# A change to a kernel

A Trainium2 kernel in raw Bass. Each change is traced through the code before it is run; then its result is given, and at the end why.

## The inputs

From the reference program:

~~~python
D_MODEL = 2048
BATCH = 1
SEQ = 512
DEPTH = 1
CHUNK = 64
N_MEM = 256
RMS_EPS = 1e-5
NEG_INF = -1e30
A_HEAD_DIM = 64
A_WIDTH = D_MODEL // 4
A_HEADS = A_WIDTH // A_HEAD_DIM
A_PREV_CHUNKS = 8
A_MAX_REL = 128
B_HEAD_DIM = 64
B_WIDTH = D_MODEL // 2
B_HEADS = B_WIDTH // B_HEAD_DIM
B_LORA_W = 64
B_LORA_A = 64
B_LORA_V = 32
B_LORA_G = 160
B_GN_EPS = 64e-5
C_HEAD_DIM = 64
C_WIDTH = D_MODEL // 4
C_HEADS = C_WIDTH // C_HEAD_DIM
C_KV_HEADS = 2
C_KV_WIDTH = C_KV_HEADS * C_HEAD_DIM
C_WINDOW = 128
C_PREV_CHUNKS = C_WINDOW // CHUNK - 1
T5_BUCKETS = 32
T5_MAX_DIST = 128
MIX_WIDTH = A_WIDTH + B_WIDTH + C_WIDTH
X_HEADS = 4
X_HEAD_DIM = 128
X_WIDTH = X_HEADS * X_HEAD_DIM
D_FF = 4 * D_MODEL
B_SHIFT_SIZES = (B_WIDTH, B_WIDTH, B_WIDTH, B_LORA_W, B_LORA_A, B_LORA_G)
B_SHIFT_WIDTH = sum(B_SHIFT_SIZES)
B_SHIFT_SPLITS = [int(i) for i in np.cumsum(B_SHIFT_SIZES)[:-1]]
B_OFF = 3 * A_WIDTH
C_OFF = B_OFF + B_SHIFT_WIDTH
~~~

The reference program's inputs, by name, type and shape:

~~~text
x: float32 [1, 512, 2048]
mem: float32 [1, 256, 2048]
norm_mix: float32 [1, 2048]
w_in: float32 [1, 2048, 5664]
w_vres_down: float32 [0, 2048, 32]
w_out: float32 [1, 2048, 2048]
a_rel_bias: float32 [1, 257, 8]
rwkv_mu: float32 [1, 3360]
rwkv_mu_vres: float32 [0, 32]
rwkv_w0: float32 [1, 1024]
rwkv_w_up: float32 [1, 64, 1024]
rwkv_a0: float32 [1, 1024]
rwkv_a_up: float32 [1, 64, 1024]
rwkv_v0: float32 [0, 1024]
rwkv_v_up: float32 [0, 32, 1024]
rwkv_g_up: float32 [1, 160, 1024]
rwkv_k_k: float32 [1, 1024]
rwkv_k_a: float32 [1, 1024]
rwkv_r_k: float32 [1, 16, 64]
rwkv_ln_w: float32 [1, 1024]
rwkv_ln_b: float32 [1, 1024]
c_sinks: float32 [1, 8]
t5_bias: float32 [32, 8]
norm_x: float32 [1, 2048]
norm_mem: float32 [1, 2048]
x_wq: float32 [1, 2048, 512]
x_wk: float32 [1, 2048, 512]
x_wv: float32 [1, 2048, 512]
x_wo: float32 [1, 512, 2048]
norm_mlp: float32 [1, 2048]
mlp_w1: float32 [1, 2048, 8192]
mlp_w2: float32 [1, 8192, 2048]
norm_final: float32 [2048]
~~~

## The kernel

This version passes the check below. Parts that the changes do not touch are left out, as marked.

~~~python
from contextlib import ExitStack
import numpy as np
import concourse.bass as bass
from concourse import mybir
F32 = mybir.dt.float32
F32R = mybir.dt.float32r
ALU = mybir.AluOpType
ACT = mybir.ActivationFunctionType
P = 128
SEQ, D, N_MEM, D_FF = 512, 2048, 256, 8192
TT = SEQ // P
KT = D // P
# ... lines 13 to 18 left out
UNITS = 8
RAW = 4
LORA_W, PAIR_W, REST_W = 288, 384, 512
SPL_IN, SPL = 3, 2
SPLIT_W = max(SPL_IN * 2 * PAIR_W, SPL * 2 * REST_W)
# ... lines 24 to 26 left out
G_IN = G_A + A_TILES // 3
G_XK, G_XV = G_IN, G_IN + 1
G_WR, G_WA = G_IN + 2, G_IN + 4
G_XQ, G_XO, G_MLP = G_IN + 6, G_IN + 7, G_IN + 8
# ... lines 31 to 33 left out
FT = D_FF // MLP_CHUNKS // P
FOLD = 7
RMS_EPS, GN_EPS = 1e-5, 64e-5
LOGW = float(np.exp(-0.5))
MASKED = -1e30
# ... lines 39 to 44 stand in the diff
B = 32
def hybrid_layer(nc, x, x_turned, mem_turned, gains, w_lora, w_pairs, w_rest, w_down, pair_prm, fin_prm, gup_tail, lora_mu,
                 a_line, c_line, sinks, norm_final, out):
    top = ExitStack()
    with top:
        def alloc(stack):
            return lambda name, shape, dt=F32: stack.enter_context(nc.sbuf_tensor(name, shape, dt))
# ... lines 52 to 54 left out
        act_hi = sb("act_hi", [P, KT, SEQ], F32R)
        act_lo = sb("act_lo", [P, KT, SEQ], F32R)
        w_raw = sb("w_raw", [P, RAW, 2 * REST_W])
        w_hi = sb("w_hi", [P, SPLIT_W], F32R)
        w_lo = sb("w_lo", [P, SPLIT_W], F32R)
        ident = sb("ident", [P, P])
# ... lines 61 to 64 left out
        rms = sb("rms", [P, 8])
        rq = sb("rq", [P, 8, TT])
        ps = top.enter_context(nc.psum_tensor("ps", [P, 8, 512], F32))
# ... lines 68 to 126 left out
        mid_hi = s3("mid_hi", [P, 8, SEQ], F32R)
        mid_lo = s3("mid_lo", [P, 8, SEQ], F32R)
# ... lines 129 to 133 left out
        xk_t, xv_t = s3("xk_t", [P, 4, N_MEM]), s3("xv_t", [P, 4, N_MEM])
# ... lines 135 to 145 left out
        xq_t = s6("xq_t", [P, 4, SEQ])
        xv_tok = s6("xv_tok", [P, 2, 512])
        x_zero = s6("x_zero", [P, N_MEM])
        x_s, x_p, x_pT = s6("x_s", [P, 2, N_MEM]), s6("x_p", [P, 4, N_MEM]), s6("x_pT", [P, 2, N_MEM])
# ... lines 150 to 174 left out
        HALF = (slice(0, L), slice(L, P))
# ... lines 176 to 184 left out
        def bank(b):
            return ps[:, b, :]
# ... lines 187 to 198 left out
        def in_slot(buf, n):
            first = n % SPL_IN * 2 * PAIR_W
            return buf[:, first:first + width_of("lora" if n < UNITS else "pair")]
        def rest_slot(buf, u):
            return buf[:, u % SPL * 2 * REST_W:(u % SPL + 1) * 2 * REST_W]
# ... lines 204 to 212 left out
        S_XK, S_XV, S_WR, S_WA, S_XQ, S_XO, S_MLP = 0, 1, 2, 6, 10, 11, 15
        RWKV_KT = list(range(4, 12))
        ATT_KT = [0, 1, 2, 3, 12, 13, 14, 15]
        def tiles_of(buf):
            return lambda kt: buf[:, kt, :]
        def cross_in(act, mid):
            def tile(kt):
                if kt < 8:
# ... lines 221 to 227 stand in the diff
        A11, A12, A21, A22, S1, S2, S4 = range(7)
        M1, M2, M6, M5 = (A11, B11, True, 0, 0), (A12, B21, True, 0, 0), (S2, BT, False, 0, 1), (S1, B11, True, 1, 1)
        M7, M3, M4 = (A21, B12, False, 1, 1), (S4, B22, False, 0, 1), (A22, B21, False, 1, 0)
        PRODUCTS = ((M1, M2, M6, M5, M7, M3, M4), (M1, M2, M6, M5, M7, M4, M3))
# ... lines 232 to 239 left out
        def low_of(a):
            return (first_lo, 0) if a == A11 else (sum_lo, a)
        def quarter(buf, slot):
            return buf[:, slot, :, :].rearrange("p k n -> p (k n)")
# ... lines 244 to 250 stand in the diff
        def a_window(i):
            return 0, P * (i + 1)
        def c_window(i):
            return (0, P) if i == 0 else (P * (i - 1), 2 * P)
# ... lines 255 to 266 left out
        def _(sp):
            def unit(n_wait, slot, dst_w, src):
                if n_wait is not None:
                    sp.wait_ge(s["w_split"], n_wait)
# ... lines 271 to 324 left out
            sp.wait_ge(s["w_used"], UNITS * G_MLP)
# ... lines 326 to 339 left out
            sp.wait_ge(s["out_stored"], 16 * TT)
        @block.gpsimd
        def _(pool):
# ... lines 343 to 352 left out
            pool.sem_inc(s["zeroed"], 1)
# ... lines 354 to 470 left out
        def _(act):
            def copy(dst, src, scale=1.0):
                return nc.scalar.activation(dst, src, ACT.Copy, scale=scale)
            def hi(slot, landed, dst, used):
                act.wait_ge(w_landed[slot], 16 * landed)
                if used is not None:
                    act.wait_ge(s["w_used"], used)
                copy(dst, w_raw[:, slot, 0:dst.shape[-1]]).then_inc(s["w_hi_done"], 1)
            def hi_in(n):
                hi(n % RAW, n // RAW + 1, in_slot(w_hi, n), n - SPL_IN + 1 if n >= SPL_IN else None)
            def hi_next(g, u, last=False):
                g, u = (g, u + 1) if u + 1 < UNITS else (g + 1, 0)
                if not last:
                    hi(u % RAW, 2 * g + u // RAW + 1, rest_slot(w_hi, u), UNITS * g + u - SPL + 1)
# ... lines 485 to 487 left out
            def root(k, tiles):
                act.sem_inc(s["ssq_act"], 1)
                act.wait_ge(s["ms_ready"], k - 1)
                nc.scalar.activation(rms[:, 4:4 + tiles], rms[:, 0:tiles], ACT.Sqrt).then_inc(s["rms_sqrt"], 1)
            def load_tables(func):
                nc.scalar.activation(tiny[:, :], ident[:, 0:1], func)
                act.drain()
            def set_squares(sidx, nb):
                junk = relu_t if sidx < S_MLP else b_raw
                for t in range(TT):
                    act.wait_ge(s["bank_evac"], 4 * sidx + t + 1)
                    square_sum(t, nb, h[:, t, nb * 512:(nb + 1) * 512], junk[:, t % 2, 0:SEQ])
            def gained_hi(kt, gidx, dst, src):
                copy(dst[:, kt, :], src[:, kt, :], scale=gain[:, gidx, kt:kt + 1]).then_inc(s["norm_hi"], 1)
# ... lines 502 to 505 left out
            def squared(j, kt, dst, src):
                if kt >= 4:
                    act.wait_ge(s["sum_ready"], KT * j + kt - 3)
                nc.scalar.activation(dst[:, kt % 4, :], src[:, kt, :], ACT.Square).then_inc(s["sq_ready"], 1)
            def row_root(j, row):
                act.wait_ge(s["row_mean"], j + 1)
                nc.scalar.activation(row, row, ACT.Sqrt).then_inc(s["row_root"], 1)
            def turned_hi(k, nb, gidx, tile):
                for kt in range(4 * nb, 4 * nb + 4):
                    act.wait_ge(s["tr_mm"], KT * (k - 2) + kt + 1)
                    copy(tile(kt), bank(turn_bank(k, kt)), scale=gain[:, gidx, kt:kt + 1]).then_inc(s["norm_hi"], 1)
            act.wait_ge(s["zeroed"], 1)
# ... lines 518 to 527 left out
            def position(p, g):
# ... lines 529 to 553 left out
                if p == 3 and elem:
                    act.wait_ge(s["vtok_mm"], q + 1)
                    copy(v_tok[par][:, :], bank(3)).then_inc(s["vtok_ev"], 1)
                if p == 4 and elem:
                    act.wait_ge(s["cum_ready"], q + 1)
                    nc.scalar.activation(g_pad[:, :, 1:1 + L], chunks(cs), ACT.Exp, scale=-LOGW).then_inc(s["g_ready"], 1)
                    nc.scalar.activation(g_inv[:, :], cs[:, :], ACT.Exp, scale=LOGW).then_inc(s["g_ready"], 1)
                if p == 5 and fin:
                    act.wait_ge(s["gate_mm"], f + 1)
                    copy(gs[:, :], bank(5)).then_inc(s["gate_ev"], 1)
                if p == 6 and elem:
                    act.wait_ge(s["ss_max"], q + 1)
                    nc.scalar.activation(pad[1][:, 1:1 + SEQ], pad[1][:, 1:1 + SEQ], ACT.Sqrt).then_inc(s["ss_sqrt"], 1)
                if p == 7 and fin:
                    act.wait_ge(s["var_eps"], f + 1)
                    nc.scalar.activation(ysq[:, :], ysq[:, :], ACT.Sqrt).then_inc(s["var_sqrt"], 1)
                if p == 7 and elem:
                    load_tables(ACT.Exp)
                if p == 9 and elem:
                    act.wait_ge(s["ktok_mm"], q + 1)
                    copy(k_tok[par][:, :], bank(3)).then_inc(s["ktok_ev"], 1)
                if p == 13 and elem:
                    act.wait_ge(s["btok_mm"], q + 1)
                    copy(b_tok[par][:, :], bank(3)).then_inc(s["btok_ev"], 1)
                if p == 22 and elem:
                    act.wait_ge(s["turned"], T_PER_PAIR * (q + 1))
                    for k in range(4):
                        rows, first = block_rows(k), k % 2 * B
# ... lines 582 to 588 left out
            for g in range(G_IN):
                _, (c, chain), (f, fin) = stages(g)
                if fin:
# ... lines 592 to 594 left out
                    copy(yc[:, :], bank(7)).then_inc(s["y_ev"], 1)
                for u in range(UNITS):
# ... lines 597 to 610 left out
                    if chain:
                        act.wait_ge(s["z_mm"], NC * c + u + 1)
                        copy(z_s[:, :], ps[:, 6, 0:L]).then_inc(s["z_ev"], 1)
                    position(3 * u, g)
                    if chain:
                        act.wait_ge(s["u_mm"], NC * c + u + 1)
                        copy(u_s[:, :], ps[:, 6, L:2 * L]).then_inc(s["u_ev"], 1)
# ... lines 618 to 620 left out
            def att_turned(n, half):
# ... lines 622 to 625 left out
                copy(att_pT[:, half, 0:keys], ps[:, 6, 0:keys]).then_inc(s["pT_ev"], 1)
# ... lines 627 to 635 left out
            def att_step(st):
# ... lines 637 to 642 left out
                if n >= 0 and n % 4 == 3:
                    t = n // 4
                    act.wait_ge(s["o_mm"], n + 1)
                    copy(act_hi[:, t if t < 4 else t + 8, :], bank(7)).then_inc(s["o_hi"], 1)
            act.wait_ge(s["sink_in"], 16)
            for g in range(G_XK, G_XQ):
                for u in range(UNITS):
# ... lines 650 to 653 left out
                    if v < TT:
                        act.wait_ge(s["vt_mm"], v + 1)
                        copy(vt[:, v, :], ps[:, 6:8, :].rearrange("p a b -> p (a b)")[:, 0:640]).then_inc(s["vt_ev"], 1)
                    if 4 <= v < 4 + PAIRS:
                        act.wait_ge(s["y_landed"], 16 * PAIRS)
                        copy(act_hi[:, v, :], y_in[:, v - 4, :]).then_inc(s["y_hi"], 1)
                    for st in att_steps(v) if g < G_WA else ():
                        att_step(st)
                    if g >= G_WA and u % 4 == 0 and v > UNITS * (G_WA - G_XK):
                        nb = (v - UNITS * (G_WA - G_XK)) // 4 - 1
# ... lines 664 to 683 stand in the diff
                    if n >= 4:
                        act.wait_ge(s["xpT_mm"], n - 3)
                    nc.scalar.activation(x_p[:, n % 4, :], x_s[:, n % 2, :], ACT.Exp, bias=x_c[:, n % 4, 1:2],
                                         scale=rq[:, 0, n % 4:n % 4 + 1],
                                         accum_out=x_c[:, n % 4, 2:3]).then_inc(s["xp_exp"], 1)
                n = st - 2
                if 0 <= n < 16:
# ... lines 691 to 703 stand in the diff
                    turned_hi(3, u // 2 - 1, 3, tiles_of(act_hi))
            def up_hi(c, u):
                g = G_MLP + c
                hi(u % RAW, 2 * g + u // RAW + 1, rest_slot(w_hi, u), UNITS * g + u - SPL + 1)
            def op_hi(c, n):
# ... lines 709 to 715 left out
                copy(b_hi[:, n % 2, :], b_raw[:, b, :]).then_inc(s["op_hi"], 1)
            def mid_squares(c, last=False):
# ... lines 718 to 725 left out
                if last:
                    act.wait_ge(s["raw_done"], 4 * c + 2)
                    copy(quarter(sum_hi, A21), quarter(sums, A21)).then_inc(s["mh_done"], 1)
# ... lines 729 to 733 left out
            def sum_his(c):
                for i, a in ((2, S2), (1, S1), (3, A21), (4, S4)):
                    act.wait_ge(s["s_ready"], 4 * c + i)
                    copy(quarter(sum_hi, a), quarter(sums, a)).then_inc(s["mh_done"], 1)
# ... lines 738 to 763 left out
            for u in range(UNITS):
                if u + 2 < UNITS - 1:
                    up_hi(MLP_CHUNKS, u + 2)
                if u == UNITS - 4:
                    act.wait_ge(w_landed[3], 16 * (2 * G_LAST + 2))
                    act.wait_ge(s["op_used"], op_used_at(MLP_CHUNKS - 2, 13))
                    copy(b_hi[:, 0, :], w_raw[:, 3, :]).then_inc(s["w_hi_done"], 1)
# ... lines 771 to 774 left out
            for t in range(TT):
                act.wait_ge(s["bank_evac"], 4 * (S_MLP + 3) + t + 1)
# ... lines 777 to 779 left out
                nc.scalar.activation(rms[:, 4 + t:5 + t], rms[:, t:t + 1], ACT.Sqrt).then_inc(s["rms_sqrt"], 1)
                act.wait_ge(s["last_root"], t + 1)
                copy(h[:, t, 0:3 * 512], h[:, t, 0:3 * 512], scale=rms[:, t:t + 1]).then_inc(s["out_scaled"], 1)
        @block.vector
        def _(dve):
            V = nc.vector
            def lo(n, slot, dst, high):
                dve.wait_ge(s["w_hi_done"], n + 1)
                V.tensor_tensor(dst, w_raw[:, slot, 0:dst.shape[-1]], high.bitcast(F32),
                                ALU.subtract).then_inc(s["w_split"], 1)
            def lo_in(n):
                lo(n, n % RAW, in_slot(w_lo, n), in_slot(w_hi, n))
            def lo_next(g, u, last=False):
                g, u = (g, u + 1) if u + 1 < UNITS else (g + 1, 0)
                if not last:
                    lo(UNITS * g + u, u % RAW, rest_slot(w_lo, u), rest_slot(w_hi, u))
# ... lines 796 to 799 left out
            def inverse_rms(k, tiles, parts):
                dve.wait_ge(s["ssq_act"], k - 1)
                V.tensor_reduce(rms[:, 0:tiles], ssq[:, 0:tiles, 0:parts], axis=mybir.AxisListType.X, op=ALU.add)
                dve.drain()
                V.tensor_scalar(rms[:, 0:tiles], rms[:, 0:tiles], 1.0 / D, RMS_EPS, ALU.mult, ALU.add).then_inc(s["ms_ready"], 1)
                dve.wait_ge(s["rms_sqrt"], k - 1)
                V.reciprocal(rms[:, 0:tiles], rms[:, 4:4 + tiles])
                dve.drain()
            def summed(j, kt, total, sq):
                dve.wait_ge(s["sq_ready"], KT * j + kt + 1)
                if kt == 0:
                    V.tensor_copy(total, sq[:, 0, :]).then_inc(s["sum_ready"], 1)
                else:
                    dve.wait_ge(s["sum_ready"], KT * j + kt)
# ... lines 814 to 820 left out
            def gained_lo(k, kt, gidx, dst_hi, dst_lo, src):
                dve.wait_ge(s["norm_hi"], KT * k + kt + 1)
                V.scalar_tensor_tensor(dst_lo[:, kt, :], src[:, kt, :], gain[:, gidx, kt:kt + 1],
                                       dst_hi[:, kt, :].bitcast(F32), ALU.mult, ALU.subtract).then_inc(s["norm_lo"], 1)
# ... lines 825 to 828 left out
            def turned_lo(k, nb, gidx, tile_hi, tile_lo):
                for kt in range(4 * nb, 4 * nb + 4):
                    dve.wait_ge(s["norm_hi"], KT * k + kt + 1)
                    V.scalar_tensor_tensor(tile_lo(kt), bank(turn_bank(k, kt)), gain[:, gidx, kt:kt + 1],
                                           tile_hi(kt).bitcast(F32), ALU.mult, ALU.subtract).then_inc(s["norm_lo"], 1)
            dve.wait_ge(s["gain_in"], 16)
            dve.wait_ge(s["zeroed"], 1)
# ... lines 836 to 854 left out
            def position(p, g):
# ... lines 856 to 885 left out
                if p == 5 and elem:
                    dve.wait_ge(s["ss_mm"], q + 1)
                    V.tensor_scalar(T2, bank(4), 1e-24, None, ALU.max).then_inc(s["ss_max"], 1)
                if p == 5 and fin:
                    dve.wait_ge(s["var_mm"], f + 1)
                    V.tensor_scalar(ysq[:, :], bank(3), GN_EPS, None, ALU.add).then_inc(s["var_eps"], 1)
# ... lines 892 to 918 left out
                if p == 10 and elem:
# ... lines 920 to 922 left out
                    V.tensor_tensor(bonv[q % 3][:, :], bank(5), vv[:, :], ALU.mult).then_inc(s["bon_ev"], 1)
# ... lines 924 to 958 left out
            def evacuate(g, m):
                if m < 2:
                    dve.wait_ge(s["in_done"], 2 * g + m + 1)
                else:
                    dve.wait_ge(s["w_used"], UNITS * (g + 1))
# ... lines 964 to 1067 left out
            def add_set(units, par, nb, seams=None):
                if seams is None:
                    dve.wait_ge(s["w_used"], units)
                for t in range(TT):
                    if seams is not None and t < 3:
                        dve.wait_ge(s["seam"], seams + t + 1)
                    elif seams is not None:
                        dve.wait_ge(s["w_used"], units)
                    dst = h[:, t, nb * 512:(nb + 1) * 512]
                    V.tensor_tensor(dst, dst, bank(4 * par + t), ALU.add).then_inc(s["bank_evac"], 1)
            def scaled_by_row(units, dst):
                dve.wait_ge(s["w_used"], units)
# ... lines 1080 to 1089 stand in the diff
                    v = UNITS * (g - G_XK) + u
                    todo = att_steps(v) if g < G_WA else []
                    for st in todo:
# ... lines 1093 to 1098 stand in the diff
                        lo_next(g, u)
                    if v == 2:
                        row_mean(1, mem_row, 5, N_MEM)
                        inverse_row(1, mem_row)
                    if 4 <= v < 4 + PAIRS:
                        dve.wait_ge(s["y_hi"], v - 3)
                        V.tensor_tensor(act_lo[:, v, :], y_in[:, v - 4, :], act_hi[:, v, :].bitcast(F32),
                                        ALU.subtract).then_inc(s["y_lo"], 1)
                    if g < G_WR and u == UNITS - 1:
# ... lines 1108 to 1130 stand in the diff
                    if n >= 2:
                        dve.wait_ge(s["xp_exp"], n - 1)
                    V.tensor_tensor_reduce(out=x_s[:, n % 2, :], in0=ps[:, n % 2, 0:N_MEM], in1=x_zero[:, :],
                                           scale=1.0, scalar=-3e38, op0=ALU.add, op1=ALU.max,
                                           accum_out=x_c[:, n % 4, 0:1]).then_inc(s["xs_max"], 1)
                    dve.wait_ge(s["xs_max"], n + 1)
                    V.tensor_scalar(x_c[:, n % 4, 1:2], x_c[:, n % 4, 0:1], rq[:, 0, n % 4:n % 4 + 1], -1.0,
                                    ALU.mult, ALU.mult).then_inc(s["xs_neg"], 1)
                n = st - 1
                if 0 <= n < 16:
                    dve.wait_ge(s["xp_exp"], n + 1)
                    V.reciprocal(x_c[:, n % 4, 0:1], x_c[:, n % 4, 2:3])
                    dve.drain()
                    V.tensor_scalar(x_p[:, n % 4, :], x_p[:, n % 4, :], x_c[:, n % 4, 0:1], None,
                                    ALU.mult).then_inc(s["xp_ready"], 1)
# ... lines 1146 to 1155 stand in the diff
                    add_set(UNITS * G_XO + u + 1, (S_XO + u // 2) % 2, u // 2)
            def up_lo(c, u):
                lo(UNITS * (G_MLP + c) + u, u % RAW, rest_slot(w_lo, u), rest_slot(w_hi, u))
            def op_lo(c, n):
                dve.wait_ge(s["op_hi"], 14 * c + n + 1)
# ... lines 1161 to 1189 left out
            def op_add(c, n):
# ... lines 1191 to 1194 left out
                for t in range(2):
                    dst = h[:, 2 * i + t, cols]
                    V.tensor_tensor(dst, dst, bank(2 * SET_OF[n] + t), ALU.add).then_inc(s["op_evac"], 1)
            def rectified(c, m):
                if m < 3:
                    dve.wait_ge(s["f_done"], 3 * c + m + 1)
                else:
                    dve.wait_ge(s["w_used"], UNITS * (G_MLP + c + 1))
# ... lines 1203 to 1250 left out
            for u in range(UNITS):
# ... lines 1252 to 1254 left out
                if u == 2:
# ... lines 1256 to 1258 left out
                    last.then_inc(s["rq_ready"], 1)
                if u == 5:
                    dve.wait_ge(s["row_mm"], 3)
                    V.tensor_copy(inv_row, bank(0)).then_inc(s["op_evac"], 2)
# ... lines 1263 to 1270 left out
            for u in range(UNITS):
# ... lines 1272 to 1275 left out
                nb = u // 2
                if u % 2 == 0 and u:
                    dve.wait_ge(s["gout_in"], 16)
                    dve.wait_ge(s["squares_done"], nb)
# ... lines 1280 to 1284 left out
            def finish(t):
# ... lines 1286 to 1289 left out
                V.tensor_scalar(rms[:, one], rms[:, one], 1.0 / D, RMS_EPS, ALU.mult, ALU.add).then_inc(s["ms_ready"], 1)
                dve.wait_ge(s["rms_sqrt"], t + 3)
                V.reciprocal(rms[:, one], rms[:, 4 + t:5 + t]).then_inc(s["last_root"], 1)
# ... lines 1293 to 1295 left out
            for t in range(TT):
                dve.wait_ge(s["last_done"], t + 1)
                dst = h[:, t, 3 * 512:]
                V.tensor_tensor(dst, dst, bank(4 * ((S_MLP + 3) % 2) + t), ALU.add).then_inc(s["bank_evac"], 1)
                if t:
                    finish(t - 1)
            finish(TT - 1)
        @block.tensor
        def _(pe):
            mm = nc.tensor.matmul
            def split_mm(dst, a_hi, a_lo, b_hi, b_lo, start, stop, again=False):
                mm(dst, a_hi, b_hi, start=start, stop=False, skip_group_check=again)
                mm(dst, a_hi, b_lo, start=False, stop=False, skip_group_check=again)
                return mm(dst, a_lo, b_hi, start=False, stop=stop, skip_group_check=again)
            def row_of_sums(j, total, b, n):
                pe.wait_ge(s["ones_set"], 1)
                pe.wait_ge(s["sum_ready"], KT * (j + 1))
# ... lines 1313 to 1318 stand in the diff
                last.then_inc(s["tr_mm"], 1)
            def both(dst, lhsT, rhs, start, stop):
                for hf in HALF:
                    last = mm(dst[hf], lhsT[hf], rhs[hf], start=start, stop=stop)
# ... lines 1323 to 1331 left out
            def diagonal_grams(b, lhsT, rhs):
                for c in range(NC):
                    for k in (0, 2, 1, 3):
                        hf, cols = HALF[k // 2], block_cols(c, k)
# ... lines 1336 to 1365 left out
            def position(p, g):
# ... lines 1367 to 1370 left out
                if p == 0 and elem:
# ... lines 1372 to 1376 left out
                    mm(bank(4), prm[0:L, N_PRM:], lora[0:L, 0, :], start=True, stop=True).then_inc(s["zw_mm"], 1)
                    mm(bank(5), prm[L:P, N_PRM:], lora[L:P, 0, :], start=True, stop=True).then_inc(s["za_mm"], 1)
# ... lines 1379 to 1383 left out
                if p == 4 and elem:
                    pe.wait_ge(s["sq_k"], q + 1)
                    pe.wait_ge(s["zw_ev"], q + 1)
                    mm(bank(4), ones2[:, :], T1, start=True, stop=True).then_inc(s["ss_mm"], 1)
                if p == 5 and fin:
# ... lines 1389 to 1394 left out
                    mm(bank(3), mean2[:, :], ysq[:, :], start=True, stop=True).then_inc(s["var_mm"], 1)
                    pe.wait_ge(s["fprm_in"], 32 * (f + 1))
                    mm(bank(5), fprm[:, 2:2 + P], lora[:, 1, :], start=True, stop=False)
                    mm(bank(5), gup2[96:P, :], lora[96:P, 2, :], start=False, stop=True).then_inc(s["gate_mm"], 1)
                if p == 8 and elem:
# ... lines 1400 to 1403 left out
                    mm(bank(5), ones2[:, :], T1, start=True, stop=True).then_inc(s["bon_mm"], 1)
# ... lines 1405 to 1480 left out
            for g in range(G_IN):
                _, (c, chain), _ = stages(g)
                cols = (0, P, 160) if g == 0 else (0, P, 2 * P)
                for u in range(UNITS):
                    pe.wait_ge(s["w_split"], UNITS * g + u + 1)
                    wh = in_slot(w_hi, UNITS * g + u).rearrange("p (c n) -> p c n", c=2)
                    wl = in_slot(w_lo, UNITS * g + u).rearrange("p (c n) -> p c n", c=2)
# ... lines 1488 to 1490 left out
                    if g == 0:
                        pe.wait_ge(s["norm_lo"], 2 * u + 2 if u else 1)
                    for third in range(3):
# ... lines 1494 to 1500 left out
                        for k, m in combos[2 * third:2 * third + 2]:
                            kt = 2 * u + k
                            if g == 0 and kt == 1:
                                pe.wait_ge(s["norm_lo"], 2)
# ... lines 1505 to 1511 left out
                    last.then_inc(s["w_used"], 1)
            v_src = [att_pT[:, 0, :]] + [pad[i][:, 1:1 + SEQ] for i in range(3)] + [att_pT[:, 1, :]]
            def v_tiles(kb):
                if kb:
                    pe.wait_ge(s["vt_ev"], kb)
# ... lines 1517 to 1520 left out
            def att_scores(n):
                kind, t, i, key0, keys = unit_of(n)
                if n == 0:
                    pe.wait_ge(s["vt_ev"], TT)
# ... lines 1525 to 1541 left out
            def att_out(n):
# ... lines 1543 to 1546 left out
                nb = keys // P
# ... lines 1548 to 1560 left out
            def rest_unit(n, u, stationary, a_hi, a_lo, kts, cols, par, first, last_kt, reused, side=None, turned_out=None,
                          by_bank=False):
                pe.wait_ge(s["w_split"], n + 1)
                wh = rest_slot(w_hi, u).rearrange("p (c n) -> p c n", c=2)
                wl = rest_slot(w_lo, u).rearrange("p (c n) -> p c n", c=2)
                combos = [(k, m) for m in range(4) for k in range(2)] if by_bank else [(k, m) for k in range(2) for m in range(4)]
                for i, (k, m) in enumerate(combos):
                    kt = kts[k]
                    if side is not None:
                        side(i)
                    mp = slice(m * P, (m + 1) * P)
                    if kt == first and reused is not None:
                        pe.wait_ge(s["bank_evac"], 4 * reused + m + 1)
                    if kt == first and turned_out is not None:
                        pe.wait_ge(s["norm_lo"], turned_out + m + 1)
                    start, stop = kt == first, kt == last_kt
                    if stationary == "w":
                        last = split_mm(ps[:, 4 * par + m, 0:cols], wh[:, k, mp], wl[:, k, mp],
                                        a_hi(kt), a_lo(kt), start, stop)
                    else:
                        last = split_mm(bank(4 * par + m), a_hi(kt)[:, mp], a_lo(kt)[:, mp], wh[:, k, :], wl[:, k, :],
                                        start, stop)
                    if by_bank and stop and m < 3:
                        last.then_inc(s["seam"], 1)
                last.then_inc(s["w_used"], 1)
            pe.wait_ge(s["norm_lo"], 2 * KT)
# ... lines 1587 to 1589 left out
            for g in range(G_XK, G_XQ):
                for u in range(UNITS):
                    v = UNITS * (g - G_XK) + u
                    todo = att_steps(v) if g < G_WA else []
                    turned_nb = (v - UNITS * (G_WA - G_XK)) // 4 - 1 if g >= G_WA and u % 4 == 1 else -1
                    def side(i):
                        if v == 0 and i < 3:
                            pe.wait_ge(s["in_evac"], 3 * (G_IN - 1) + i + 1)
                        if v == 2 and i == 0:
                            row_of_sums(1, mem_sum, 5, N_MEM)
                        if v < TT and i == 4:
                            v_tiles(v)
                        if turned_nb >= 0 and i % 2 == 0:
                            turn_h(2, 4 * turned_nb + i // 2)
                        if len(todo) == 1 and i % 2 == 1:
                            att_part(todo[0], i // 2)
                        elif len(todo) == 2:
                            att_part(todo[i // 4], i % 4)
                    n = UNITS * g + u
                    if g < G_WR:
                        rest_unit(n, u, "w", tiles_of(mem_hi), tiles_of(mem_lo), (2 * u, 2 * u + 1), N_MEM, 0, 0, KT - 1,
                                  S_XK if g == G_XV else None, side)
                        continue
                    kts = RWKV_KT if g < G_WA else ATT_KT
                    nb = (v - 2 * UNITS) // 4 % 4
                    sidx = (S_WR if g < G_WA else S_WA) + nb
                    if g == G_WR and u == 0:
                        pe.wait_ge(s["y_lo"], PAIRS)
                    if g == G_WA and u < 4:
                        pe.wait_ge(s["o_lo"], 2 * u + 2)
                    reused = sidx - 1 if sidx <= S_WA else None if sidx == S_WA + 1 else sidx - 2
                    k0 = 2 * (u % 4)
                    rest_unit(n, u, "a", tiles_of(act_hi), tiles_of(act_lo), kts[k0:k0 + 2], 512,
# ... lines 1623 to 1646 stand in the diff
                       start=True, stop=True).then_inc(s["xs_mm"], 1)
# ... lines 1648 to 1677 stand in the diff
                if opening:
                    pe.wait_ge(s["norm_lo"], 3 * KT + 2 * u + 2)
                wh = rest_slot(w_hi, u).rearrange("p (c n) -> p c n", c=2)
                wl = rest_slot(w_lo, u).rearrange("p (c n) -> p c n", c=2)
                combos = [(k, m) for k in range(2) for m in range(FT)]
                if u == UNITS - 1 or u == 0 and not opening:
                    combos = [(k, m) for m in range(FT) for k in range(2)]
                for i, (k, m) in enumerate(combos):
                    kt, mp = 2 * u + k, slice(m * P, (m + 1) * P)
                    if opening and u == 1 and i < 4:
                        turn_h(3, 12 + i)
                    if opening and u == 4 and i == 0:
                        pe.wait_ge(s["ones_set"], 2)
                        pe.wait_ge(s["rq_ready"], 2)
                        pe.wait_ge(s["norm_lo"], 4 * KT)
                        mm(bank(0), one_t[:, :], inv_row, start=True, stop=True).then_inc(s["row_mm"], 1)
                    if kt == 0 and opening:
                        pe.wait_ge(s["bank_evac"], 4 * (S_MLP - 2) + m + 1)
                        pe.wait_ge(s["norm_lo"], 3 * KT + 8 + m + 1)
# ... lines 1697 to 1702 left out
                last.then_inc(s["w_used"], 1)
# ... lines 1704 to 1726 left out
            def whole_product(u, t, k):
# ... lines 1728 to 1730 left out
                wh, wl = (b_hi[:, 0, :], b_lo[:, 0, :]) if u == UNITS - 1 else (rest_slot(w_hi, u), rest_slot(w_lo, u))
                wh, wl = wh.rearrange("p (c n) -> p c n", c=2), wl.rearrange("p (c n) -> p c n", c=2)
# ... lines 1733 to 1742 left out
            for u in range(UNITS - 2):
                pe.wait_ge(s["w_split"], n + u + 1)
                pe.wait_ge(s["ml_done"], 7 * (MLP_CHUNKS - 1) + 2 * (u % 2) + 2)
                for k in range(2):
                    for t in range(TT):
# ... lines 1748 to 1751 left out
                        if u == 4 and k == 0:
                            pe.wait_ge(s["bank_evac"], 4 * S_MLP + t + 1)
                        last = whole_product(u, t, k)
                last.then_inc(s["w_used"], 1)
            pe.wait_ge(s["w_split"], n + UNITS)
            for t in range(TT):
                pe.wait_ge(s["bank_evac"], 4 * (S_MLP + 1) + t + 1)
# ... lines 1759 to 1762 left out
def kernel(x, mem, norm_mix, w_in, w_vres_down, w_out, a_rel_bias, rwkv_mu, rwkv_mu_vres, rwkv_w0, rwkv_w_up, rwkv_a0,
           rwkv_a_up, rwkv_v0, rwkv_v_up, rwkv_g_up, rwkv_k_k, rwkv_k_a, rwkv_r_k, rwkv_ln_w, rwkv_ln_b, c_sinks,
           t5_bias, norm_x, norm_mem, x_wq, x_wk, x_wv, x_wo, norm_mlp, mlp_w1, mlp_w2, norm_final):
    import math
    import concourse.bacc as _bacc
    from concourse.bass_utils import run_bass_kernel_spmd as _run
    def units(w):
        rows, cols = w.shape
# ... lines 1771 to 1776 stand in the diff
    c_off = b_off + 3 * b_w + LORA_W
    pair_of = [np.concatenate([wi[:, b_off + j * b_w + p * P:b_off + j * b_w + (p + 1) * P] for j in range(3)], axis=1)
               for p in range(PAIRS)]
    q_cols = np.concatenate([np.arange(hd * L, (hd + 1) * L) for t in range(4) for hd in (t, 4 + t)])
    w_c = np.concatenate([wi[:, c_off + q_cols], wi[:, c_off + 512:c_off + 768]], axis=1)
    w_lora = units(wi[:, b_off + 3 * b_w:c_off])
    w_pairs = np.concatenate(by_columns(w_c, PAIR_W) + [units(w) for w in pair_of] + by_columns(wi[:, 0:b_off], PAIR_W))
    wo_p = np.concatenate([wo[0:1536], wo[1536 + q_cols]])
    w1, w2 = arr(mlp_w1)[0], arr(mlp_w2)[0]
    mlp, down = [], []
    for c in range(MLP_CHUNKS):
        f = slice(c * FT * P, (c + 1) * FT * P)
        mlp += by_columns(w1[:, f], REST_W)
        if c == MLP_CHUNKS - 1:
            mlp += by_columns(w2[f], REST_W)
            continue
        for half in range(2):
            for i in range(2):
                for j in range(2):
# ... lines 1796 to 1802 stand in the diff
    mu = arr(rwkv_mu)[0]
    vecs = [mu[0:1024], mu[1024:2048], mu[2048:3072], arr(rwkv_w0)[0], arr(rwkv_a0)[0], arr(rwkv_k_k)[0],
            arr(rwkv_k_a)[0], arr(rwkv_r_k)[0].reshape(-1)]
    prm = np.stack([v.reshape(PAIRS, P) for v in vecs], axis=2)
    wa_up = np.concatenate([arr(rwkv_w_up)[0], arr(rwkv_a_up)[0]], axis=0).reshape(P, PAIRS, P).transpose(1, 0, 2)
    g_up = arr(rwkv_g_up)[0].reshape(160, PAIRS, P).transpose(1, 0, 2)
    fin = np.stack([arr(rwkv_ln_w)[0].reshape(PAIRS, P), arr(rwkv_ln_b)[0].reshape(PAIRS, P)], axis=2)
    mul = mu[3072:]
    rel_a = np.clip(np.arange(A_KEYS + P - 1) - (P - 1), -128, 128) + 128
    dist = (P - 1) - np.arange(C_KEYS + P - 1)
    near = np.abs(dist)
# ... lines 1814 to 1832 left out
~~~

## The check

Each version is built for the chip and then run in the instruction-level simulator with its race detector on. The run must end, and the outputs must be finite and agree with the reference within bounds. A version can fail by a data race, a semaphore race, a deadlock, NaN or inf, wrong values, a read of memory that it has not written, or a refusal by the build. The simulator fills memory that was never written with NaN and refuses most reads of bytes that still belong to an earlier tile.

## Change 1, to the kernel above

~~~diff
--- before.py
+++ after.py
@@ -39,6 +39,7 @@
 A_KEYS, C_KEYS = 512, 256
 ATT_PAIRS = 32
 X_SCALE = 128.0 ** -0.5
+XQ_UNITS = ((0, 0), (1, 0), (0, 1), (1, 1), (2, 0), (2, 1), (3, 0), (3, 1))
 MU_R, MU_K, MU_V, W0, A0, K_K, K_A, R_K, N_PRM = range(9)
 HALF_W0, HALF_A0, ONE_MINUS_KA = range(3)
 LEVELS = [2, 4, 8, 16]
@@ -221,7 +222,13 @@
                     return act[:, 4 + kt, :]
                 return mid[:, kt - 4, :] if kt < 12 else act[:, kt, :]
             return tile
+        def x_steps(v):
+            if v == UNITS:
+                return list(range(12, 19))
+            return list(range(4 * (v - 4), 4 * (v - 3))) if v in (4, 5) else [2 * v - 4, 2 * v - 3] if v in (6, 7) else []
         def turn_bank(k, kt):
+            if k == 2 and kt >= 12:
+                return kt % 4
             sidx = S_WA if k == 2 else S_XO
             return 4 * ((sidx + kt // 4) % 2) + kt % 4
         B11, B12, B21, B22, BT = range(5)
@@ -244,7 +251,8 @@
         def att_steps(v):
             if v < 4:
                 return []
-            steps_ = [v - 4] if v < 23 else [2 * v - 27, 2 * v - 26] if v < 28 else [v + 1]
+            first = v - 4 + min(max(v - 19, 0) // 2, 5)
+            steps_ = [first, first + 1] if v in (20, 22, 24, 26, 28) else [first]
             return [st for st in steps_ if st <= ATT_PAIRS]
         def mem_tiles(p, g):
             return range(2 * (p - 9), 2 * (p - 8)) if g == G_IN - 1 and 9 <= p < 17 else ()
@@ -664,20 +672,7 @@
                         set_squares(S_WA + nb, nb)
                     if g >= G_WA and u % 4 == 1 and v > UNITS * (G_WA - G_XK) + 1:
                         turned_hi(2, (v - UNITS * (G_WA - G_XK)) // 4 - 1, 1, cross_in(act_hi, mid_hi))
-            for u in range(UNITS):
-                hi_next(G_XQ, u)
-                if u == 0:
-                    load_tables(ACT.Sqrt)
-                    set_squares(S_WA + 3, 3)
-                if u == 1:
-                    turned_hi(2, 3, 1, cross_in(act_hi, mid_hi))
-                if u == 2:
-                    root(2, TT)
-                    load_tables(ACT.Exp)
-            for kb in range(2):
-                act.wait_ge(s["xvt_mm"], kb + 1)
-                copy(xv_tok[:, kb, :], bank(6)).then_inc(s["xvt_ev"], 1)
-            for st in range(16 + 3):
+            def x_step(st):
                 n = st
                 if n < 16:
                     act.wait_ge(s["xs_neg"], n + 1)
@@ -691,13 +686,30 @@
                     act.wait_ge(s["xpT_mm"], n + 1)
                     if n >= 2:
                         act.wait_ge(s["xo_mm"], n - 1)
-                    copy(x_pT[:, n % 2, :], ps[:, 2 + n % 2, 0:N_MEM]).then_inc(s["xpT_ev"], 1)
+                    copy(x_pT[:, n % 2, :], ps[:, 2, n % 2 * N_MEM:(n % 2 + 1) * N_MEM]).then_inc(s["xpT_ev"], 1)
                 n = st - 3
                 if n >= 0 and n % 4 == 3:
                     act.wait_ge(s["xo_mm"], n + 1)
-                    copy(mid_hi[:, n // 4, :], bank(4 + (n // 4) % 2)).then_inc(s["xo_hi"], 1)
+                    copy(mid_hi[:, n // 4, :], bank(3)).then_inc(s["xo_hi"], 1)
+            for u in range(UNITS):
+                hi_next(G_XQ, u)
+                if u == 0:
+                    turned_hi(2, 3, 1, cross_in(act_hi, mid_hi))
+                    load_tables(ACT.Sqrt)
+                    set_squares(S_WA + 3, 3)
+                if u == 2:
+                    root(2, TT)
+                    load_tables(ACT.Exp)
+                if u == 3:
+                    for kb in range(2):
+                        act.wait_ge(s["xvt_mm"], kb + 1)
+                        copy(xv_tok[:, kb, :], bank(2)).then_inc(s["xvt_ev"], 1)
+                for st in x_steps(u):
+                    x_step(st)
             for u in range(UNITS):
                 hi_next(G_XO, u)
+                for st in x_steps(UNITS + u):
+                    x_step(st)
                 if u % 2 == 0 and u:
                     set_squares(S_XO + u // 2 - 1, u // 2 - 1)
                 if u % 2 == 1 and u > 1:
@@ -1080,10 +1092,9 @@
                 dve.wait_ge(s["row_ready"], 2)
                 for m in range(4):
                     V.tensor_tensor(dst[:, m, :], ps[:, m, 0:N_MEM], mem_row, ALU.mult).then_inc(s["bank_evac"], 1)
-            def copy_set(units, sidx, dst, n):
+            def copy_query(m, units):
                 dve.wait_ge(s["w_used"], units)
-                for m in range(4):
-                    V.tensor_copy(dst[:, m, :], ps[:, 4 * (sidx % 2) + m, 0:n]).then_inc(s["bank_evac"], 1)
+                V.tensor_copy(xq_t[:, m, :], bank(4 + m)).then_inc(s["bank_evac"], 1)
             dve.wait_ge(s["sink_in"], 16)
             for g in range(G_XK, G_XQ):
                 for u in range(UNITS):
@@ -1093,6 +1104,9 @@
                         att_step(st)
                         if st == todo[0]:
                             lo_next(g, u)
+                    if g == G_WR + 1 and u % 4 == 3 or g == G_WR and u == 7:
+                        nb = (v - UNITS * 2) // 4 % 4
+                        add_set(UNITS * g + u + 1, 0, nb, 3 * nb)
                     for st in todo:
                         att_out_lo(st)
                     if not todo:
@@ -1108,23 +1122,15 @@
                         scaled_by_row(UNITS * (g + 1), (xk_t, xv_t)[g - G_XK])
                     if g == G_WR and u == 3:
                         dve.wait_ge(s["h_in"], 16 * TT)
-                    if g >= G_WR and u % 4 == 3:
+                    if g == G_WR and u == 3:
+                        add_set(UNITS * g + u + 1, 0, 0, 0)
+                    if g >= G_WA and u % 4 == 3:
                         nb = (v - UNITS * 2) // 4 % 4
-                        add_set(UNITS * g + u + 1, nb % 2 if g >= G_WA else 0, nb, 3 * nb if g < G_WA else None)
+                        add_set(UNITS * g + u + 1, nb % 2, nb)
                     if g >= G_WA and u % 4 == 1 and v > UNITS * (G_WA - G_XK) + 1:
                         turned_lo(2, (v - UNITS * (G_WA - G_XK)) // 4 - 1, 1, cross_in(act_hi, mid_hi),
                                   cross_in(act_lo, mid_lo))
-            for u in range(UNITS):
-                lo_next(G_XQ, u)
-                if u == 1:
-                    turned_lo(2, 3, 1, cross_in(act_hi, mid_hi), cross_in(act_lo, mid_lo))
-                if u == 2:
-                    inverse_rms(2, TT, 4)
-                    V.tensor_scalar(rq[:, 0, :], rms[:, 0:TT], X_SCALE, None, ALU.mult).then_inc(s["rq_ready"], 1)
-            copy_set(UNITS * (G_XQ + 1), S_XQ, xq_t, SEQ)
-            dve.wait_ge(s["zeroed"], 2)
-            dve.wait_ge(s["rq_ready"], 1)
-            for st in range(16 + 3):
+            def x_step(st):
                 n = st
                 if n < 16:
                     dve.wait_ge(s["xs_mm"], n + 1)
@@ -1146,10 +1152,27 @@
                 n = st - 3
                 if n >= 0 and n % 4 == 3:
                     dve.wait_ge(s["xo_hi"], n // 4 + 1)
-                    V.tensor_tensor(mid_lo[:, n // 4, :], bank(4 + (n // 4) % 2), mid_hi[:, n // 4, :].bitcast(F32),
+                    V.tensor_tensor(mid_lo[:, n // 4, :], bank(3), mid_hi[:, n // 4, :].bitcast(F32),
                                     ALU.subtract).then_inc(s["xo_lo"], 1)
             for u in range(UNITS):
+                if u in (3, 4, 6):
+                    copy_query({3: 0, 4: 1, 6: 2}[u], UNITS * G_XQ + u)
+                lo_next(G_XQ, u)
+                if u == 0:
+                    turned_lo(2, 3, 1, cross_in(act_hi, mid_hi), cross_in(act_lo, mid_lo))
+                if u == 2:
+                    inverse_rms(2, TT, 4)
+                    V.tensor_scalar(rq[:, 0, :], rms[:, 0:TT], X_SCALE, None, ALU.mult).then_inc(s["rq_ready"], 1)
+                    dve.wait_ge(s["zeroed"], 2)
+                    dve.wait_ge(s["rq_ready"], 1)
+                for st in x_steps(u):
+                    x_step(st)
+            for u in range(UNITS):
+                if u == 0:
+                    copy_query(3, UNITS * (G_XQ + 1))
                 lo_next(G_XO, u)
+                for st in x_steps(UNITS + u):
+                    x_step(st)
                 if u % 2 and u > 1:
                     turned_lo(3, u // 2 - 1, 3, tiles_of(act_hi), tiles_of(act_lo))
                 if u % 2:
@@ -1313,6 +1336,8 @@
                 mm(ps[:, b, 0:n], ones[:, :], total, start=True, stop=True).then_inc(s["row_mm"], 1)
             def turn_h(k, kt):
                 pe.wait_ge(s["bank_evac"], 4 * ((S_WA if k == 2 else S_XO) + kt // 4 + 1))
+                if k == 2 and kt >= 12:
+                    pe.wait_ge(s["norm_lo"], k * KT + kt - 3)
                 for t in range(TT):
                     last = nc.tensor.transpose(ps[:, turn_bank(k, kt), t * P:(t + 1) * P], h[:, t, kt * P:(kt + 1) * P],
                                                ident[:, :])
@@ -1623,24 +1648,17 @@
                               nb % 2 if g >= G_WA else 0, kts[0], kts[-1], reused, side,
                               2 * KT + 4 * (nb - 2) if g >= G_WA and nb >= 2 else None,
                               g < G_WA and u % 4 in (0, 3))
-            for u in range(UNITS):
-                def side(i):
-                    if u == 1 and i % 2 == 0:
-                        turn_h(2, 12 + i // 2)
-                pe.wait_ge(s["norm_lo"], 2 * KT + 2 * u + 2)
-                rest_unit(UNITS * G_XQ + u, u, "w", cross_in(act_hi, mid_hi), cross_in(act_lo, mid_lo), (2 * u, 2 * u + 1),
-                          SEQ, S_XQ % 2, 0, KT - 1, S_XQ - 2, side, 2 * KT + 8)
-            for kb in range(2):
+            def x_values(kb):
                 if kb:
                     pe.wait_ge(s["xvt_ev"], kb)
                 for t in range(4):
-                    last = nc.tensor.transpose(ps[:, 6, t * P:(t + 1) * P], xv_t[:, t, kb * P:(kb + 1) * P], ident[:, :])
+                    last = nc.tensor.transpose(ps[:, 2, t * P:(t + 1) * P], xv_t[:, t, kb * P:(kb + 1) * P], ident[:, :])
                 last.then_inc(s["xvt_mm"], 1)
-            pe.wait_ge(s["xvt_ev"], 2)
-            pe.wait_ge(s["bank_evac"], 4 * S_XO)
-            for st in range(16 + 3):
+            def x_step(st):
                 n = st
                 if n < 16:
+                    if n % 4 == 0:
+                        pe.wait_ge(s["bank_evac"], 4 * S_XQ + n // 4 + 1)
                     if n >= 2:
                         pe.wait_ge(s["xs_max"], n - 1)
                     mm(ps[:, n % 2, 0:N_MEM], xq_t[:, n // 4, (n % 4) * P:(n % 4 + 1) * P], xk_t[:, n // 4, :],
@@ -1648,30 +1666,57 @@
                 n = st - 2
                 if 0 <= n < 16:
                     pe.wait_ge(s["xp_ready"], n + 1)
-                    if n >= 2:
-                        pe.wait_ge(s["xpT_ev"], n - 1)
+                    pe.wait_ge(s["xpT_ev"], n) if n else pe.wait_ge(s["xvt_ev"], 2)
                     for b in range(2):
-                        last = nc.tensor.transpose(ps[:, 2 + n % 2, b * P:(b + 1) * P], x_p[:, n % 4, b * P:(b + 1) * P],
-                                                   ident[:, :])
+                        last = nc.tensor.transpose(ps[:, 2, n % 2 * N_MEM + b * P:n % 2 * N_MEM + (b + 1) * P],
+                                                   x_p[:, n % 4, b * P:(b + 1) * P], ident[:, :])
                     last.then_inc(s["xpT_mm"], 1)
                 n = st - 3
                 if n >= 0:
                     t, i = n // 4, n % 4
                     pe.wait_ge(s["xpT_ev"], n + 1)
-                    if i == 0 and t >= 2:
-                        pe.wait_ge(s["xo_lo"], t - 1)
+                    if i == 0 and t:
+                        pe.wait_ge(s["xo_lo"], t)
                     for b in range(2):
-                        last = mm(ps[:, 4 + t % 2, i * P:(i + 1) * P], xv_tok[:, b, t * P:(t + 1) * P],
+                        last = mm(ps[:, 3, i * P:(i + 1) * P], xv_tok[:, b, t * P:(t + 1) * P],
                                   x_pT[:, n % 2, b * P:(b + 1) * P], start=b == 0, stop=b == 1)
                     last.then_inc(s["xo_mm"], 1)
-            pe.wait_ge(s["xo_lo"], 4)
+            for u, (m, half) in enumerate(XQ_UNITS):
+                n = UNITS * G_XQ + u
+                pe.wait_ge(s["w_split"], n + 1)
+                pe.wait_ge(s["norm_lo"], 3 * KT if half else 2 * KT + 8)
+                wh = rest_slot(w_hi, u).rearrange("p (c n) -> p c n", c=8)
+                wl = rest_slot(w_lo, u).rearrange("p (c n) -> p c n", c=8)
+                todo = x_steps(u)
+                for k in range(8):
+                    kt = 8 * half + k
+                    if u == 0 and k >= 4:
+                        turn_h(2, 8 + k)
+                    if u == 3 and k % 4 == 0:
+                        x_values(k // 4)
+                    if len(todo) == 4 and k % 2 == 0:
+                        x_step(todo[k // 2])
+                    if len(todo) == 2 and k in (2, 6):
+                        x_step(todo[k // 4])
+                    if kt == 0:
+                        pe.wait_ge(s["bank_evac"], 4 * (S_WA + 3) + m + 1)
+                    last = split_mm(bank(4 + m), wh[:, k, :], wl[:, k, :], cross_in(act_hi, mid_hi)(kt),
+                                    cross_in(act_lo, mid_lo)(kt), kt == 0, kt == KT - 1)
+                last.then_inc(s["w_used"], 1)
             for u in range(UNITS):
                 nb, k0 = u // 2, 2 * (u % 2)
+                todo = x_steps(UNITS + u)
                 def side(i):
+                    if u == 0 and i == 0:
+                        pe.wait_ge(s["xo_lo"], 2)
+                    if u == 1 and i % 4 == 0:
+                        pe.wait_ge(s["xo_lo"], 3 + i // 4)
+                    if todo and i:
+                        x_step(todo[i - 1])
                     if u % 2 == 1 and u > 1 and i < 4:
                         turn_h(3, 4 * (nb - 1) + i)
                 rest_unit(UNITS * G_XO + u, u, "a", tiles_of(mid_hi), tiles_of(mid_lo), (k0, k0 + 1), 512, (S_XO + nb) % 2,
-                          0, 3, S_XO + nb - 2, side, 3 * KT + 4 * (nb - 2) if nb >= 2 else None)
+                          0, 3, S_XQ if nb < 2 else S_XO + nb - 2, side, 3 * KT + 4 * (nb - 2) if nb >= 2 else None)
             def up_unit(c, u, opening=False):
                 n = UNITS * (G_MLP + c) + u
                 pe.wait_ge(s["w_split"], n + 1)
@@ -1771,6 +1816,9 @@
         return w.reshape(rows // (2 * P), 2, P, cols).transpose(0, 2, 1, 3).reshape(rows // (2 * P), P, 2 * cols)
     def by_columns(w, n):
         return [units(w[:, j:j + n]) for j in range(0, w.shape[1], n)]
+    def by_heads(w):
+        return np.stack([w[hf * 8 * P:(hf + 1) * 8 * P, m * P:(m + 1) * P].reshape(8, P, P).transpose(1, 0, 2).reshape(P, 8 * P)
+                         for m, hf in XQ_UNITS])
     arr = np.asarray
     wi, wo = arr(w_in)[0], arr(w_out)[0]
     b_off, b_w = 1536, 1024
@@ -1796,7 +1844,7 @@
                     rows, cols = c * FT * P + i * 2 * P, j * 2 * REST_W + half * REST_W
                     down.append(units(w2[rows:rows + 2 * P, cols:cols + REST_W]))
     w_rest = np.concatenate([units(arr(x_wk)[0]), units(arr(x_wv)[0])] + by_columns(wo_p[512:1536], REST_W)
-                            + by_columns(np.concatenate([wo_p[0:512], wo_p[1536:]]), REST_W) + [units(arr(x_wq)[0])]
+                            + by_columns(np.concatenate([wo_p[0:512], wo_p[1536:]]), REST_W) + [by_heads(arr(x_wq)[0])]
                             + by_columns(arr(x_wo)[0], REST_W) + mlp)
     def feature(v):
         return arr(v).reshape(-1, P).T
~~~

### Trace

1. Hunks in order.
- `XQ_UNITS`: (head, half) order of the eight query units.
- `x_steps`: v=4→0..3, 5→4..7, 6→8,9, 7→10,11, 8→12..18. `turn_bank(2, kt≥12)` becomes banks 0..3.
- `att_steps`: double steps at v=20,22,24,26,28.
- ACT: `x_step` runs inside the XQ and XO loops; `xv_tok` and `x_pT` come from bank 2, `mid_hi` from bank 3; `turned_hi(2,3)` moves to u=0.
- DVE: `copy_query` from bank 4+m (`bank_evac`); WR `add_set` moved earlier; `turned_lo(2,3)` at u=0; `mid_lo` from bank 3.
- PE: new `norm_lo` wait in `turn_h`; `x_values`, `x_step`, new XQ loop; XO `side` waits on `xo_lo`; `reused` changed.
- Host: `by_heads`.

2. `att_steps`: v=19→15; 20→16,17; 21→18; 22→19,20; 23→21; 24→22,23; 26→25,26; 28→28,29; 29→30; 30→31; 31→32. Steps 0..32 appear once each, all with g<G_WA.

3. Moved `add_set` at v=23,27,31: nb=1,2,3, seams 3·nb, as before. Steps there are 21, 27, 32; each list is non-empty, so `lo_next` has already run. It only precedes `att_out_lo`, whose body is left out. `h_in` was awaited at v=19. The `bank_evac` order is unchanged.

4. `turn_h(2,12..15)` into banks 0..3 at XQ u=0, k=4..7. It needs `bank_evac ≥ 4*(6+4)=40`: WA set 3, added from banks 4..7. Banks 0..3 last held the kt 8..11 transposes (sidx 8, parity 0). The new wait is `norm_lo ≥ 32+12-3=41`, the increment of kt=8's `turned_lo`; kt=15 needs 44, that of kt=11. ACT's read of those banks precedes through `norm_hi`. ACT issues `turned_hi(2,3)` after `hi_next(G_XQ,0)`, DVE `turned_lo` after `lo_next`; neither needs PE beyond those transposes.

5. Query matmuls into bank 4+m. Wait at kt=0: `bank_evac ≥ 36+m+1`, the add of WA set 3 from bank 4+m. Before that the bank held kt 4..7 transposes, read by `norm_lo` 37..40, and WA nb=3 waited on them. Half 0 needs `norm_lo ≥ 40` (kt 0..7), half 1 needs 48. `by_heads` lays out [P, 8 k, 128], matching `c=8`; width 1024 = 2·REST_W. Each head has its own bank, so interleaved groups keep their written bits.

6. `copy_query`: head 0 ends at u=2, `w_used = 8·G_XQ+3`; head 1 at u=3 (+4); head 2 at u=5 (+6); head 3 at u=7 (+8). The waits match. `bank_evac` becomes 41..44, and PE's `x_step` waits `40+n//4+1`. Is there a cycle at u=4? DVE: `copy_query(1)`, `lo_next` (unit 5, whose hi needs `w_used` +3), then steps 0..3, fed by PE inside unit 4, which needs `w_split` +5 from DVE u=3. Step 4 (u=5) needs 42, given at DVE u=4. Step 8 (u=6, k=2) needs 43: DVE u=6 start, after steps 4..7 and `w_used` +6. Step 12 (XO u=0, i=1) needs 44: first item of DVE's XO loop. No cycle forms.

7. Banks 0/1 for scores, 2 for values: last readers are `turned_lo` kt 12..15, and PE passed `norm_lo ≥ 48` at u=2. `x_values(1)` waits `xvt_ev ≥ 1`; the first probability transpose waits `xvt_ev ≥ 2`. Does the half-bank scheme in bank 2 overlap PE and ACT? Transpose n waits `xpT_ev ≥ n`, so copy n−1 is finished; copy n waits `xpT_mm ≥ n+1`. Strict alternation.

8. Bank 3: matmul n with i=0, t≥1 waits `xo_lo ≥ t`, DVE's read, which follows ACT's through `xo_hi`. ACT copies after `xo_mm ≥ n+1`, n=4t+3. Each i group has `start=b == 0` and finishes before the next, so cleared bits cost nothing.

9. `mid_hi`/`mid_lo` are written now while XQ still runs: do they overwrite the query inputs? `cross_in` gives `act[:, 4+kt]` for kt<8, `mid[:, kt-4]` for kt 8..11, that is mid 4..7, else act. The attention writes mid 0..3. Disjoint. Readers of `act` in XQ against `turned_hi(3,·)` at XO u=3: ordered through `tr_mm`, later in PE's matmul stream; the Trainium skill, "TensorE: Matmul & The Clock Gate", states that matmuls start and complete in program order.

10. XO unit 0: par = (11+0)%2 = 1, banks 4..7, kts (0,1). `reused=S_XQ`: `bank_evac ≥ 41+m`, the query copy of bank 4+m. `xo_lo ≥ 2` at i=0: head 1 ends at n=7, step 10, run in XQ u=7 on all engines. Combos i=1..7 carry steps 12..18. Wait at i=3 is 44, already met. Step 18 (n=15) increments `xo_mm` to 16; ACT and DVE then give `xo_lo`=4. Unit 1 waits 3 at i=0 (kt 2) and 4 at i=4 (kt 3), matching the tiles read. ACT's `hi_next(G_XO,0)` needs `w_used ≥ 8·G_XO−1`; it is met before the steps.

11. XO nb=1 (u=2): par 0, banks 0..3, with only `bank_evac ≥ 41+m`. Who read those banks last? Banks 0/1: DVE's `xs_max` for n=14,15; PE waited `xp_ready ≥ 16`, downstream of `xs_max`→`xs_neg`→`xp_exp`. Bank 2: ACT copy n=15, PE waited `xpT_ev ≥ 16`. Bank 3: `xo_lo ≥ 4` at u=1. All three closed. Set counts continue at 45, as the passing code had it.

12. Buffer names used earlier than before: `xq_t`, `xv_tok`, `x_s`, `x_p`, `x_pT`, `x_c` come from `s6`. In the passing code their first writes stood after the whole XQ group; now they fall at XQ u=3. `rest_unit`, `inverse_rms(2)` and `root(2)` touch `act`, `mid`, `rms`, `ssq`. `set_squares(S_WA+3,3)` uses `relu_t` as junk at ACT u=0; DVE's `copy_query(0)` follows `inverse_rms`, with `ssq_act ≥ 1`. What `s6` overlays is left out. `x_zero`: `zeroed ≥ 2` is awaited at u=2, before step 0; the Pool's condition for that increment is left out, so a dependence on the end of XQ cannot be read.

13. `ssq_act` is raised by `act.sem_inc`, a sequencer increment; the Trainium skill, "PSUM — Partial Sum Buffer", warns such an increment is no completion signal. In the passing order `turned_hi` and `hi_next` stood between squares and `root`; now two `hi_next` copies do. Whether `square_sum` drains is left out. `load_tables` drains before the squares, not after.

14. ACT's `x_pT` write waits `xo_mm ≥ n−1`; `x_p` exp waits `xpT_mm ≥ n−3`; DVE `x_s` waits `xp_exp ≥ n−1`. Within each step, PE order is scores, transpose, output; transpose n=st−2 needs ACT's copy of step st−1, which needs only PE step st−1. `rq` is written at DVE u=2 and waited by `rq_ready`; ACT reads it after `xs_neg`. `x_c[:, n%4, 0]` rewritten four steps later, behind `xp_exp` waits.

15. Weighing: the printed lines show no cycle, unguarded bank or wrong index. The riskiest new access is XO set 1 writing banks 0..3 under a wait that concerns banks 4..7; it is closed by `xp_ready`, `xpT_ev ≥ n+1` and `pe.wait_ge(s["xo_lo"], 3 + i // 4)`. The open risks are the unseen `s6` overlay and Pool conditions. The forecast is a pass.

Verdict before the run: it passes the check (chance of passing: 77 in 100).

### Result

The version passed the check. It also gave the right result on a Trainium2 chip.

## Why change 1 passed

A near version failed with a data race:

~~~text
PsumBankConflict: PSUM bank conflict (core 0): PE WRITE(ps) and the earlier Activation READ(ps) both use PSUM bank 2, partitions 0-31, and nothing orders them: the earlier instruction is Activation instruction #752 and engine PE is only synchronized with Activation instructions through #750.
Prior Instruction I-3652 : ACT Activation wait:S[xpT_mm]>=1 out=[dt.float32@x_pT_set:[[512, 128], [1, 256]]] in=[dt.float32@ps_set+1024:[[4096, 128], [1, 256]], 0, 1, 0] func=ActivationFunctionType.Copy  update:S[xpT_ev]++1
[cut]
~~~

From that version to this one:

~~~diff
--- before.py
+++ after.py
@@ -1667,5 +1667,5 @@
                 if 0 <= n < 16:
                     pe.wait_ge(s["xp_ready"], n + 1)
-                    pe.wait_ge(s["xpT_ev"], n - 1) if n >= 2 else pe.wait_ge(s["xvt_ev"], 2)
+                    pe.wait_ge(s["xpT_ev"], n) if n else pe.wait_ge(s["xvt_ev"], 2)
                     for b in range(2):
                         last = nc.tensor.transpose(ps[:, 2, n % 2 * N_MEM + b * P:n % 2 * N_MEM + (b + 1) * P],
~~~

The tightest place is bank 2. The passing code alternated banks 2 and 3 (`ps[:, 2 + n % 2, ...]`), so the lagging wait `xpT_ev ≥ n - 1` was enough: transpose n only had to follow the copy of n−2 out of its own bank. The change packs both slots into halves of bank 2. The Trainium skill, "PSUM — Partial Sum Buffer", gives the deciding rule: two engines on one bank × quadrant collide even at different addresses. Transpose n must therefore follow ACT's copy n−1. `pe.wait_ge(s["xpT_ev"], n) if n else pe.wait_ge(s["xvt_ev"], 2)` does that, and `act.wait_ge(s["xpT_mm"], n + 1)` orders the other direction.

The near version kept the lag of two. Its message names I-3652, the copy waiting on `xpT_mm>=1`, so n=0, reading 256 columns at `ps_set+1024` (2·512, bank 2, first half). The PE write is cut from the message, but the code fixes it: transpose n=2 there waits `xpT_ev ≥ 1`, so the one write to bank 2 left unordered against that copy is transpose n=1 into columns 256..511, which waited only on `xp_ready ≥ 2` and `xvt_ev ≥ 2`. The wait `xpT_ev ≥ n + 1` of output matmul 0 comes later, after the transpose in step 3. By the skill such overlap raises `PSUM_COLLISION` with wrong reads; the near version on a chip: not run.

The trace in hindsight. The forecast was right. Step 7 decided it, with "Transpose n waits `xpT_ev ≥ n`", though step 15 ranked XO set 1 as riskier.

Steps 6 and 10 miscount the `w_used` wait of `hi_next`, which is `UNITS * g + u - SPL + 1` after `u` is advanced. Unit 5 of XQ needs +4, not "+3", and `hi_next(G_XO, 0)` needs `w_used ≥ 8·G_XO`, not `8·G_XO−1`. Both counts are reached when PE ends the unit two back, so no cycle follows. Step 12 puts all the first writes at XQ u=3; that holds for `xq_t` and `xv_tok`, while `x_s`, `x_p`, `x_pT` and `x_c` are first written at u=4. Step 13 is right about what stands between the squares and `root`: the two `hi_next` calls (u=1, u=2) are there in both versions, and only `turned_hi` left.

Steps 3, 12 and 13 rested on left-out lines: the body of `att_out_lo`, the `s6` overlay, the Pool's second `zeroed` increment, `square_sum`. The run settles that `zeroed ≥ 2` at u=2 forms no cycle, and the detector reported no race from the earlier `s6` writes.

To carry over. When two alternating PSUM banks are folded into halves of one bank, recount the producer's wait: it must cover the reader of the immediately preceding slot, because PE and ACT conflict by bank × quadrant, not by address.
